# A change to a kernel

A Trainium2 kernel in Tile. Each change is traced through the code before it is run; then its result is given, and at the end why.

## The inputs

From the reference program:

~~~python
D_MODEL = 2048
BATCH = 1
SEQ = 256
DEPTH = 1
DEC_BATCH = 8
DEC_SEQ = 8
PAST_LEN = 2048
PAGE_SIZE = 128
MIX_WIDTH = D_MODEL
M_WIDTH = MIX_WIDTH // 2
M_HEADS = 4
M_DH = M_WIDTH // M_HEADS
G_WIDTH = MIX_WIDTH // 2
G_HEADS = 4
G_DK = G_WIDTH // 2 // G_HEADS
G_DV = G_WIDTH // G_HEADS
G_LOWRANK = 16
GLA_NORMALIZER = 16.0
D_FF = 11 * D_MODEL // 4
CONV_W = 3
CHUNK = 128
EPS = 1e-6
NEG_BIG = -1e30
kernel_name = "hybrid_mlstm_gla_convffn_step"
_drawn_inputs = setup_inputs
def setup_inputs(seed: int = 0) -> dict:
    key = jax.random.key(seed)
    ks = jax.random.split(key, 32)
    n_in = sum(_in_sizes())
    nrm = jax.random.normal
    f32 = jnp.float32
    return {
        "x_prompt": nrm(ks[0], (BATCH, SEQ, D_MODEL), f32),
        "x_sample": nrm(ks[1], (DEC_BATCH, DEC_SEQ, D_MODEL), f32),
        "state_mlstm_C": 0.05 * nrm(ks[2], (DEPTH, DEC_BATCH, M_HEADS, M_DH, M_DH), f32),
        "state_mlstm_n": 0.05 * nrm(ks[3], (DEPTH, DEC_BATCH, M_HEADS, M_DH), f32),
        "state_mlstm_m": nrm(ks[4], (DEPTH, DEC_BATCH, M_HEADS), f32),
        "state_gla_S": 0.05 * nrm(ks[5], (DEPTH, DEC_BATCH, G_HEADS, G_DK, G_DV), f32),
        "state_ffn_conv": nrm(ks[6], (DEPTH, DEC_BATCH, CONV_W - 1, D_FF), f32),
        "w_in": nrm(ks[7], (DEPTH, D_MODEL, n_in), f32) * D_MODEL ** -0.5,
        "mlstm_i_bias": 0.1 * nrm(ks[8], (DEPTH, M_HEADS), f32),
        "mlstm_f_bias": 3.0 + 0.5 * nrm(ks[9], (DEPTH, M_HEADS), f32),
        "gla_alpha_up": nrm(ks[10], (DEPTH, G_LOWRANK, G_HEADS * G_DK), f32) * G_LOWRANK ** -0.5,
        "gla_alpha_bias": 0.01 * nrm(ks[11], (DEPTH, G_HEADS * G_DK), f32),
        "mlstm_head_norm_w": 1.0 + 0.05 * nrm(ks[12], (DEPTH, M_WIDTH), f32),
        "gla_head_norm_w": 1.0 + 0.05 * nrm(ks[13], (DEPTH, G_WIDTH), f32),
        "w_branch_a": nrm(ks[14], (DEPTH, M_WIDTH, D_MODEL), f32) * M_WIDTH ** -0.5,
        "w_branch_b": nrm(ks[15], (DEPTH, G_WIDTH, D_MODEL), f32) * G_WIDTH ** -0.5,
        "w_out": nrm(ks[16], (DEPTH, D_MODEL, D_MODEL), f32) * D_MODEL ** -0.5,
        "norm_mix_w": 1.0 + 0.05 * nrm(ks[17], (DEPTH, D_MODEL), f32),
        "norm_ffn_w": 1.0 + 0.05 * nrm(ks[18], (DEPTH, D_MODEL), f32),
        "ffn_w_up": nrm(ks[19], (DEPTH, D_MODEL, D_FF), f32) * D_MODEL ** -0.5,
        "ffn_w_gate": nrm(ks[20], (DEPTH, D_MODEL, D_FF), f32) * D_MODEL ** -0.5,
        "ffn_conv_w": nrm(ks[21], (DEPTH, CONV_W, D_FF), f32) * CONV_W ** -0.5,
        "ffn_conv_b": 0.01 * nrm(ks[22], (DEPTH, D_FF), f32),
        "ffn_w_down": nrm(ks[23], (DEPTH, D_FF, D_MODEL), f32) * D_FF ** -0.5,
        "final_norm_w": 1.0 + 0.05 * nrm(ks[24], (D_MODEL,), f32),
    }
def setup_inputs(seed=0):
    import zlib
    import numpy as np
    out = dict(_drawn_inputs(seed))
    spreads = {}
    factors = {'gla_alpha_bias': 8.0,
     'mlstm_head_norm_w': 3.758,
     'gla_head_norm_w': 3.235,
     'ffn_conv_b': 8.0}
    for name, (base, spread) in spreads.items():
        noise = np.random.default_rng([zlib.crc32(name.encode()), seed]).standard_normal(out[name].shape)
        drawn = base * np.exp(spread * noise) if base else spread * noise
        out[name] = __import__('jax').numpy.asarray(drawn.astype(out[name].dtype))
    for name, factor in factors.items():
        out[name] = (out[name] * factor).astype(out[name].dtype)
    return out
~~~

## The kernel

This version passes the check below. Parts that the changes do not touch are left out, as marked.

~~~python
from contextlib import ExitStack
import concourse.bass as bass
import concourse.tile as tile
from concourse import mybir
from concourse.masks import make_identity
from concourse._compat import with_exitstack
F32 = mybir.dt.float32
F32R = mybir.dt.float32r
U8 = mybir.dt.uint8
AF = mybir.ActivationFunctionType
ALU = mybir.AluOpType
PSUM = bass.MemoryType.PSUM
P = 128
DM = 2048
NK = DM // P
T = 256
B = 8
S = 8
NS = B * S
N = T + NS
H = 4
DH = 256
DK = 128
DV = 256
DFF = 5632
NF = DFF // P
EPS = 1e-6
RAW = 4
NWARM = 8
BIG = 3.0e38
C_MQ, C_MK, C_MV, C_MO = 0, 1024, 2048, 3072
C_MI, C_MF = 4096, 4100
C_GQ, C_GK, C_GV, C_GR = 4104, 4616, 5128, 6152
C_AL, C_GA, C_GB = 7176, 7192, 9240
TOK = ((0, 128), (128, 128), (256, 64))
@with_exitstack
def step_kernel(ctx: ExitStack, tc: tile.TileContext, a: dict):
    nc = tc.nc
    cp = ctx.enter_context(tc.tile_pool(name="cp", bufs=1))
    tmps = ctx.enter_context(tc.tile_pool(name="tmps", bufs=8))
    ring = ctx.enter_context(tc.tile_pool(name="ring", bufs=3))
    ps = ctx.enter_context(tc.tile_pool(name="ps", bufs=4, space=PSUM))
    def big():
        return ps.tile([P, 512], F32, tag="big", name="big")
    def mx(name="mx"):
        return ps.tile([P, 512], F32, tag="mx", name=name)
    def tmp(name):
        return tmps.tile([P, N], F32, tag="tmp", name=name)
    w_in = a["w_in"][0]
    def weights(src, kc, mc, halves=1, tiles=None):
        raw = ring.tile([P, kc, mc * P], F32, tag="raw", name="raw", bufs=RAW)
        nc.sync.dma_start(raw, src.rearrange("(k p) c -> p k c", p=P))
        hi, lo = tiles or [ring.tile([P, kc, mc * P], F32R, tag=t, name=t, bufs=3) for t in ("wh", "wl")]
        for i in range(halves):
            ks = slice(i * kc // halves, (i + 1) * kc // halves)
            nc.scalar.activation(hi[:, ks], raw[:, ks], AF.Copy)
            nc.vector.tensor_tensor(lo[:, ks], raw[:, ks], hi[:, ks].bitcast(F32), op=ALU.subtract)
        return hi, lo
    def mm3(out, wh, wl, xh, xl, first, last):
        head = nc.tensor.matmul(out, wh, xh, start=first, stop=False)
        nc.tensor.matmul(out, wh, xl, start=False, stop=False)
        nc.tensor.matmul(out, wl, xh, start=False, stop=last)
        return head
    def part_product(out, w, c0, k0, nk, xh, xl, parts=None):
        kc = min(4, nk - k0)
        hi, lo = parts or weights(w[k0 * P:(k0 + kc) * P, c0:c0 + 256], kc, 2)
        for m in range(2):
            for kk in range(kc):
                k = k0 + kk
                head = mm3(out[m][:, :N], hi[:, kk, m * P:(m + 1) * P], lo[:, kk, m * P:(m + 1) * P],
                           xh[k], xl[k], k == 0, k == nk - 1)
        return head
    def product(w, c0, rows, xh, xl, heads=None):
        out = [big(), big()]
        for k0 in range(0, rows // P, 4):
            head = part_product(out, w, c0, k0, rows // P, xh, xl)
            if heads is not None:
                heads.append(head)
        return out
    ident = cp.tile([P, P], F32, name="ident")
    make_identity(nc, ident)
    ones = cp.tile([P, P], F32, name="ones")
    nc.vector.memset(ones, 1.0)
    onesr = cp.tile([P, P], F32R, name="onesr")
    nc.vector.memset(onesr.bitcast(F32), 1.0)
    epsc = cp.tile([P, 1], F32, name="epsc")
    nc.gpsimd.memset(epsc, EPS)
    onec = cp.tile([P, 1], F32, name="onec")
    nc.vector.memset(onec, 1.0)
    mhalf = cp.tile([P, 3], F32, name="mhalf")
    nc.gpsimd.memset(mhalf, -0.5)
    warm = cp.tile([P, 1], F32, name="warm")
    nc.scalar.activation(warm, onec, AF.Copy)
    def warmup(n):
        pw = mx("mx0")
        for _ in range(n):
            nc.tensor.matmul(pw[:, 0:P], ones, ones, start=True, stop=True)
    vecT = cp.tile([P, 52], F32, name="vecT")
    cwT = cp.tile([P, 2, 88], F32, name="cwT")
    rstd_bc = cp.tile([P, N], F32, name="rstd_bc")
    ibias = cp.tile([P, 1], F32, name="ibias")
    dram = ctx.enter_context(tc.tile_pool(name="dram", bufs=1, space=bass.MemoryType.DRAM))
    xT_d = [dram.tile([P, 4, N], F32, name=f"xTd{c}") for c in range(4)]
    def pool(name, bufs, side=None):
        p = tc.tile_pool(name=name, bufs=bufs, side=side, reuse_waits="tile")
        return p, p.__enter__()
    h_pool, hp = pool("hp", 1, "right")
    hH = [hp.tile([P, N], F32R, name=f"hH{k}") for k in range(NK)]
    hL = [hp.tile([P, N], F32R, name=f"hL{k}") for k in range(NK)]
    mg_pool, mg = pool("mg", 1)
    def evac_scaled(dst, pt, scale):
        nc.vector.scalar_tensor_tensor(dst, pt[:, :N], scale, rstd_bc, op0=ALU.mult, op1=ALU.mult)
    with tc.tile_pool(name="st", bufs=1) as st:
        vrow = st.tile([P, 3, P], F32, name="vrow")
        nmr = st.tile([16, P], F32, name="nmr")
        nc.scalar.dma_start(nmr, a["norm_mix_w"].rearrange("o (k p) -> (o k) p", p=P))
        nmw = st.tile([P, 16], F32, name="nmw")
        xn = st.tile([P, 3, DM], F32, name="xn")
        xT = [st.tile([P, 4, N], F32, name=f"xT{c}") for c in range(4)]
        gq_ps = [big(), big()]
        gk_ps = [big(), big()]
        gb5 = mg.tile([P, 5, N], F32, name="gb5")
        alup = mg.tile([P, 512], F32R, name="alup")
        alur = gb5.rearrange("p h n -> p (h n)")[:, 0:512]
        nc.gpsimd.memset(alur, 0.0)
        def x_load(c0, c1):
            nc.sync.dma_start(xn[0:64, 2, c0:c1], a["x_sample"].rearrange("b t c -> (b t) c")[:, c0:c1])
            nc.sync.dma_start(xn[:, 0:2, c0:c1], a["x_prompt"][0].rearrange("(b p) c -> p b c", p=P)[:, :, c0:c1])
        def w_tiles():
            return [ring.tile([P, 4, 256], F32, tag="raw", name="raw", bufs=RAW)] +                    [ring.tile([P, 4, 256], F32R, tag=t, name=t, bufs=3) for t in ("wh", "wl")]
        def w_fetch(w, c0, c, k0=0, k1=4):
            return nc.sync.dma_start(w[0][:, k0:k1], w_in[(4 * c + k0) * P:(4 * c + k1) * P, c0:c0 + 256]
                              .rearrange("(k p) c -> p k c", p=P))
        def w_split(w, ks):
            raw, hi, lo = (t[:, ks] for t in w)
            nc.scalar.activation(hi, raw, AF.Copy)
            nc.vector.tensor_tensor(lo, raw, hi.bitcast(F32), op=ALU.subtract)
        def x_turns(ks):
            pts = [mx("mx2") for _ in ks]
            for js in ((0, 1), (2,)):
                for k, pt in zip(ks, pts):
                    for j in js:
                        nc.tensor.transpose(pt[:, j * P:(j + 1) * P], xn[:, j, k * P:(k + 1) * P], ident)
            return pts
        def x_hi(k, pt):
            nc.scalar.activation(hH[k], pt[:, :N], AF.Copy, scale=nmw[:, k:k + 1])
        def x_lo(k, pt):
            nc.vector.scalar_tensor_tensor(hL[k], pt[:, :N], nmw[:, k:k + 1], hH[k].bitcast(F32),
                                           op0=ALU.mult, op1=ALU.subtract)
        def x_keep(k, pt):
            nc.vector.tensor_copy(xT[k // 4][:, k % 4], pt[:, :N])
        def rows(out, w, k):
            for m in range(2):
                mm3(out[m][:, :N], w[1][:, k % 4, m * P:(m + 1) * P], w[2][:, k % 4, m * P:(m + 1) * P],
                    hH[k], hL[k], k == 0, k == NK - 1)
        with tc.manual_schedule(engines={nc.tensor.engine, nc.scalar.engine, nc.vector.engine, nc.sync.engine}):
            pv = mx("mx1")
            warmup(NWARM - 2)
            nc.tensor.transpose(pv[:, :16], nmr, ident[0:16, 0:16])
            warmup(2)
            for c in range(4):
                nc.vector.memset(xn[64:128, 2, c * 512:(c + 1) * 512], 0.0)
            nc.vector.tensor_copy(nmw, pv[:, :16])
            x_load(0, 256)
            wq, wk_ = w_tiles(), w_tiles()
            w_fetch(wq, C_GQ, 0, 0, 2)
# ... lines 167 to 170 left out
            x_load(512, 1024)
            pts = x_turns((0,)) + x_turns((1,))
            warmup(2)
            for k0 in (0, 2):
                for k in (k0, k0 + 1):
                    x_hi(k, pts[k])
                    x_lo(k, pts[k])
# ... lines 178 to 181 left out
                for k in (k0, k0 + 1):
                    x_keep(k, pts[k])
# ... lines 184 to 187 left out
            sums = st.tile([P, 3, 3], F32, name="sums")
            nc.vector.memset(sums, DM / 3.0)
            junk = st.tile([P, DM // 2], F32, name="junk")
            def x_squares(c):
                c0, c1 = ((0, 512), (512, 1536), (1536, 2048))[c]
                for j, (t0, tn) in enumerate(TOK):
                    nc.scalar.activation(junk[:tn, 0:c1 - c0], xn[:tn, j, c0:c1], AF.Square,
                                         accum_out=sums[:tn, j, c:c + 1])
            for c in range(4):
# ... lines 197 to 200 left out
                if c < 2:
                    x_load(512 * c + 1024, 512 * c + 1536)
                if c == 2:
                    for r in (16, 48, 80, 112):
                        nc.sync.dma_start(alur[r:r + 16], a["gla_alpha_up"][0])
                pts = []
                for k in range(4):
                    if c == 0 and k < 2:
                        continue
                    if c:
                        rows(gk_ps, wk_, 4 * c + k)
                    n = k - 2 if c == 0 else k
                    if c < 3 and n < 2:
                        pts += x_turns((4 * c + 4 + 2 * n, 4 * c + 5 + 2 * n))
                        for i in (2 * n, 2 * n + 1):
                            x_hi(4 * c + 4 + i, pts[i])
                            x_lo(4 * c + 4 + i, pts[i])
                        if c == 0:
                            w_split(nq, slice(2 * n, 2 * n + 2))
                        elif n == 0:
                            w_split(nq, slice(0, 4))
                            if c == 2:
                                x_squares(2)
                                rs = mg.tile([P, 5], F32, name="rs")
                                nc.vector.tensor_reduce(rs[:, 0:3], sums, axis=mybir.AxisListType.X, op=ALU.add)
                                nc.vector.tensor_scalar(rs[:, 0:3], rs[:, 0:3], 1.0 / DM, EPS, op0=ALU.mult, op1=ALU.add)
                                with tc.high_priority():
                                    nc.gpsimd.tensor_tensor(rs[:, 0:3], rs[:, 0:3], mhalf, op=ALU.pow)
                    if c == 0:
                        rows(gk_ps, wk_, k)
                    if c == 3 and k == 1:
# ... lines 232 to 235 left out
                if c < 3:
                    w_split(nk, slice(0, 4))
                    if c < 2:
                        x_squares(c)
                    else:
                        lh = [st.tile([P, P], F32, name=f"lh{j}") for j in range(3)]
                        for j in range(3):
                            spread = nc.vector.tensor_scalar(lh[j], ones, rs[:, j:j + 1], None, op0=ALU.mult)
                    for k in range(4):
                        x_keep(4 * c + 4 + k, pts[k])
                    for k in range(4):
                        rows(gq_ps, nq, 4 * c + 4 + k)
                    wk_ = nk
            gq, gk = (mg.tile([P, 2, N], F32, tag=t, name=t) for t in ("gq", "gk"))
# ... lines 250 to 255 left out
        with tc.issue_after(spread.ins):
            for c in range(4):
                nc.gpsimd.dma_start(xT_d[c], xT[c])
# ... lines 259 to 269 left out
        pv = mx("mx4")
# ... lines 271 to 278 left out
    def cw(j, c):
        return cwT[:, j // 2, (j % 2) * 44 + c:(j % 2) * 44 + c + 1]
    rows_d = dram.tile([4, 456], F32, name="rows")
    v_d = [dram.tile([P, 4, 256], F32, name=f"vd{i}") for i in range(8)]
    rs_d = dram.tile([64, 1], F32, name="rsd")
    hn_d = [dram.tile([P, 4, 160], F32, name=f"hn{i}") for i in range(8)]
    with tc.tile_pool(name="mc", bufs=1, reuse_waits="tile") as mc, \
            tc.tile_pool(name="wk", bufs=2, reuse_waits="tile") as wk:
        def w320(name):
            return wk.tile([P, N], F32, tag="w320", name=name, bufs=8)
        def srows(t):
            return t.rearrange("p (q y) -> p q y", q=4)[:, :, 0:16].rearrange("p q (g t) -> p g q t", t=S)
        segmask = mg.tile([P, N], F32, name="segmask")
# ... lines 292 to 296 left out
        pmask = mc.tile([P, 448], F32, name="pmask")
        nc.gpsimd.memset(pmask, 0.0)
        for c0 in (0, 256):
# ... lines 300 to 309 left out
        i16 = mc.tile([P, 16], F32, name="i16")
# ... lines 311 to 316 left out
        bm = mc.tile([P, 4], F32, name="bm")
        nc.gpsimd.tensor_tensor(bm, i16[:, 0:4], i16[:, 4:8], op=ALU.add)
        qz = mc.tile([P, 2, 272], F32, name="qz")
# ... lines 320 to 323 left out
        for h in (64, 32, 16, 8, 4, 2, 1):
# ... lines 325 to 331 left out
            m8 = mg.tile([P, 2, 64], U8, name=f"lvl{h}")
# ... lines 333 to 335 left out
        dg8 = mg.tile([P, 2, P], U8, name="dg8")
        nc.gpsimd.tensor_copy(dg8[:, 0], ident)
        nc.gpsimd.tensor_copy(dg8[:, 1], ident)
        galS = mc.tile([P, N], F32R, name="galS")
        mp9 = mc.tile([4, 9], F32, name="mp9")
# ... lines 341 to 345 left out
        graw = ring.tile([P, NK, 24], F32, tag="raw", name="graw", bufs=RAW)
        wv = w_in.rearrange("(k p) c -> p k c", p=P)
        nc.gpsimd.dma_start(graw[:, :, 0:8], wv[:, :, C_MI:C_MI + 8])
        nc.gpsimd.dma_start(graw[:, :, 8:24], wv[:, :, C_AL:C_AL + 16])
        pg = big()
        for k0 in range(0, NK, 8):
            raw = graw[:, k0:k0 + 8]
            wg = ring.tile([P, 8, P], F32R, tag="wh", name="wh", bufs=3)
# ... lines 354 to 362 left out
        galT = mg.tile([P, N], F32, name="galT")
# ... lines 364 to 367 left out
        fi = wk.tile([P, 456], F32, tag="bc", name="fi", bufs=2)[:, 0:N]
# ... lines 369 to 384 left out
        gw = mc.tile([96, N], F32, name="gw")
        me = mc.tile([4, 9], F32, name="me")
        cols = mc.tile([P, 3, 96], F32, name="cols")
        n0T = mc.tile([P, 2, 32], F32, name="n0T")
        def decays():
            nc.scalar.activation(gb5, gb5, AF.Exp)
            nc.scalar.activation(gb5, gb5, AF.Ln, bias=onec)
            scanned(0)
        def scanned(h):
            nc.vector.scalar_tensor_tensor(gx[h], gx[h], 0.0, gb[h], op0=ALU.min, op1=ALU.subtract)
            nc.vector.tensor_tensor_scan(gb[h], segmask, gx[h], initial=0.0, op0=ALU.mult, op1=ALU.add)
        def head_gates():
# ... lines 397 to 408 left out
            R1 = wk.tile([P, 512], F32, tag="AT", name="R1")[0:4, 0:456]
# ... lines 410 to 448 left out
        nT = mc.tile([P, 2, 36], F32, name="nT")
        asp = mc.tile([P, 2, P], F32R, name="asp")
        nc.gpsimd.memset(asp.bitcast(F32), 0.0)
        vH, vL, vs = (mc.tile([P, 2, 264], F32R, name=t)[:, :, 0:258] for t in ("vH", "vL", "vs"))
        for t, one in ((vH, 1.0), (vL, 0.0), (vs[0:64], 1.0), (vs[64:128], 0.0)):
            nc.gpsimd.memset(t[:, :, 256:258].bitcast(F32), one)
        def proj2(tag, c0, scale, heads=None):
            t = mg.tile([P, 2, N], F32, tag=tag, name=tag, bufs=1)
            for m, pt in enumerate(product(w_in, c0, DM, hH, hL, heads)):
                evac_scaled(t[:, m], pt, scale)
            return t
        def proj1(dst, c0, scale):
            pt = big()
            for k0 in (0, 8):
                hi, lo = weights(w_in[k0 * P:(k0 + 8) * P, c0:c0 + P], 8, 1)
                for kk in range(8):
                    k = k0 + kk
                    mm3(pt[:, :N], hi[:, kk], lo[:, kk], hH[k], hL[k], k == 0, k == NK - 1)
            evac_scaled(dst, pt, scale)
        def quads(name):
            t = w320(name)[:, 0:256]
            return t, t.rearrange("p (g r x) -> p g r x", g=2, r=4)
        def tok4(t):
            return t.rearrange("p (g x) -> p g x", g=2).unsqueeze(2).broadcast_to([P, 2, 4, 32])
        def turn(pairs):
            (dst, src), *rest = pairs
            first = nc.tensor.transpose(dst, src, ident)
            with tc.issue_after(first.ins):
                for dst, src in rest:
                    nc.tensor.transpose(dst, src, ident)
        def natural_pairs(pa, src):
            return [(pa[:, j * 256 + m * P:j * 256 + (m + 1) * P], src[:, m, j * P:(j + 1) * P])
                    for m in (1, 0) for j in range(2)]
        def natural(src):
            pa = mx("mx7")
            turn(natural_pairs(pa, src))
            return pa
        def turned(i, c0, heads=None):
            vt = wk.tile([P, 640], F32, tag="v", name="vt", bufs=1)
            vp = vt[:, 0:512].rearrange("p (b j m f) -> p m j b f", b=4, j=2, m=2)
            vq = vt[:, 512:640].rearrange("p (g m f) -> p m g f", g=2, m=2)
            for m, pt in enumerate(product(w_in, c0, DM, hH, hL, heads)):
                nc.vector.transpose(vp[:, m], pt[:, 0:T].rearrange("p (j b f) -> p j b f", j=2, b=4))
                nc.vector.transpose(vq[:, m], pt[:, T:N].rearrange("p (g f) -> p g f", g=2))
            nc.gpsimd.dma_start(v_d[i][:, :, 0:128], vt[:, 0:512].rearrange("p (b c) -> p b c", b=4))
            nc.gpsimd.dma_start(v_d[i][:, :, 128:256], vt[:, 512:640].unsqueeze(1).broadcast_to([P, 4, 128]))
        def fetched(i, behind):
            vn = tmps.tile([P, 4, 256], F32, tag="hn", name="vn", bufs=1)
            with tc.issue_after(behind.ins):
                for b in range(4):
                    nc.sync.dma_start(vn[32 * b:32 * b + 32], v_d[i][:, b].rearrange("(i t) c -> t i c", t=32))
            return vn
# ... lines 501 to 517 left out
        def sample_values(pi, A, w):
            for g in range(2):
                Ag = A[32 * g:32 * g + 32, 32 * g:32 * g + 32].rearrange("p (q t) -> p q t", t=S)
                def quad(r):
                    return asp[32 * r:32 * r + 32, g].rearrange("p (q y) -> p q y", q=4)[:, :, 8 * g:8 * g + 8]
                for r in (g, g + 2):
                    nc.scalar.activation(quad(r), Ag, AF.Copy)
                for r in (1 - g, 3 - g):
                    nc.vector.tensor_tensor(quad(r), Ag, quad(g).bitcast(F32), op=ALU.subtract)
            for g in range(2):
                nc.tensor.matmul(pi[:, 0:w], asp[:, g], vs[:, g, 0:w], start=False, stop=(g == 1))
        def numerators(name, A, vn, w):
            vH, vL = vn
            AH = wk.tile([P, 384], F32R, tag="AH", name="AH", bufs=1)
            AL = wk.tile([P, 384], F32R, tag="AL", name="AL", bufs=1)
            nc.scalar.activation(AH, A[:, 0:384], AF.Copy)
            nc.vector.tensor_tensor(AL, A[:, 0:384], AH.bitcast(F32), op=ALU.subtract)
            for blocks in (((0, 0),), ((0, P), (1, T))):
                po = mx(name)
                terms = [(x[:, c:c + P], v[:, j, 0:w]) for j, c in blocks for x, v in ((AH, vH), (AH, vL), (AL, vH))]
                for i, (x, v) in enumerate(terms):
                    nc.tensor.matmul(po[:, 0:w], x, v, start=(i == 0), stop=(i == len(terms) - 1))
                yield po
        def normed(po, head, floor=None):
            sc = wk.tile([P, 3, 4], F32, tag="sc", name="sc")
# ... lines 543 to 556 left out
            hs = wk.tile([P, 768], F32, tag="hs", name="hs", bufs=1)
# ... lines 558 to 569 left out
        def outer(out, kn, vn, w):
            for j in range(2):
                for i, (k_, v_) in enumerate(((kn[0], vn[0]), (kn[0], vn[1]), (kn[1], vn[0]))):
                    nc.tensor.matmul(out, k_[:, j], v_[:, j, 0:w], start=(i == 0 and j == 0), stop=(i == 2 and j == 1))
        def stacked(src, w):
            ks = wk.tile([P, 512], F32R, tag="ks", name="ks", bufs=1)
            nc.scalar.activation(ks[:, 0:w], src, AF.Copy)
            for r in (32, 96):
                nc.vector.tensor_tensor(ks[r:r + 32, 0:w], src[r:r + 32], ks[r:r + 32, 0:w].bitcast(F32), op=ALU.subtract)
            return ks[:, 0:w].bitcast(F32)
        def inter(qs, state, w):
            nd = qs.shape[1]
            for d in range(nd):
                nc.vector.tensor_copy(qzv[:, d, :, :, 0:S], qs[:, d].rearrange("p (g q t) -> p g q t", g=2, q=4))
            pi = mx("mxi")
            for g in range(2):
                for d in range(nd):
                    for r in range(4):
                        c0 = (4 * g + r) * 32
                        nc.tensor.matmul(pi[32 * r:32 * r + 32, 0:w], qz[:, d, c0:c0 + 32], state(4 * g + r, d),
                                         start=(g == 0 and d == 0), stop=False)
            return pi
        def gla_head(h, q, k, v, heads):
            def held(i):
                return tc.issue_after(heads[i].ins) if h == 0 else ExitStack()
            st0 = wk.tile([P, B, DV + 4], F32, tag="state", name="S0", bufs=3)[:, :, 0:DV]
# ... lines 596 to 600 left out
            AT = wk.tile([P, 512], F32, tag="AT", name="AT")
# ... lines 602 to 604 left out
            pr = wk.tile([P, 2, N], F32R, tag="kH", name="pr", bufs=1).rearrange("p d n -> p (d n)")[:, 0:480].bitcast(F32)
# ... lines 606 to 612 left out
            prH, prL = (wk.tile([P, 2, N], F32R, tag=t, name="pr" + t, bufs=1).rearrange("p d n -> p (d n)")[:, 0:480]
# ... lines 614 to 633 left out
                    def view(t):
                        return t[:, :w].rearrange("p (b x t) -> p b x t", x=2, t=hh)
# ... lines 636 to 673 left out
            qe = wk.tile([P, 1, 64], F32, tag="qe", name="qe", bufs=1)
# ... lines 675 to 689 left out
            ebe = wk.tile([P, B], F32, tag="ebe", name="ebe")
# ... lines 691 to 693 left out
            kH, kL = (wk.tile([P, 2, 256], F32R, tag=t, name=t, bufs=1)[:, :, 0:P] for t in ("knH", "knL"))
# ... lines 695 to 700 left out
            sp = wk.tile([P, 512], F32, tag="AT", name="sp")
            nc.scalar.copy(sp[:, 0:256], pS[:, 0:256])
            nc.gpsimd.dma_start(a["o_S_p"][0, 0, h], sp[:, 0:256])
            for b0 in range(0, B, 4):
                km = wk.tile([P, 512], F32R, tag="km", name="km")
# ... lines 706 to 719 left out
        def mlstm_head(h, q, k, v, behind, heads):
            c0t = []
            for half in range(2):
                t = wk.tile([P, 4, 2, DH + 4], F32, tag="state", name="C0", bufs=3)
# ... lines 724 to 730 left out
            kH, kL = (wk.tile([P, 2, 256], F32R, tag=t, name=t, bufs=1) for t in ("knH", "knL"))
# ... lines 732 to 735 left out
            qp, kp = ([wk.tile([P, 2, N], F32R, tag=t + i, name=t + i, bufs=1) for i in "HL"] for t in ("q", "k"))
# ... lines 737 to 742 left out
            bc = wk.tile([P, 456], F32, tag="bc", name="bc", bufs=2)
            nc.gpsimd.dma_start(bc, rows_d[h:h + 1].broadcast_to([P, 456]))
            D = wk.tile([P, 512], F32, tag="AT", name="D")
# ... lines 746 to 753 left out
            qi = wk.tile([P, 2, 64], F32, tag="qi", name="qi", bufs=1)
            nc.vector.tensor_tensor(qi, q[:, :, T:], bc[:, N:N + 64].unsqueeze(1).broadcast_to([P, 2, 64]), op=ALU.mult)
            dec = wk.tile([P, B], F32, tag="dec", name="dec")
# ... lines 757 to 765 left out
            for d in range(2):
# ... lines 767 to 770 left out
                ksum = wk.tile([P, B], F32, tag="ksum", name="ksum")
# ... lines 772 to 791 left out
            co = wk.tile([P, 512], F32, tag="AT", name="co")
# ... lines 793 to 799 left out
            for b0 in range(0, B, 2):
                km = wk.tile([P, 512], F32R, tag="km", name="km")
# ... lines 802 to 815 left out
        for h in range(H):
            if h == 2:
                gq, gk = (mg.tile([P, 2, N], F32, tag=t, name=t) for t in ("gq", "gk"))
# ... lines 819 to 850 left out
    for i, tag in enumerate(("gq", "gk", "q", "k"), 8):
        y2 = mg.tile([P, 2, N], F32R, tag=tag, name=f"y{i}", bufs=1)
        yH[i], yL[i] = y2[:, 0], y2[:, 1]
    for i in (12, 13, 14, 15, 0, 1, 2, 3, 4, 5, 6, 7):
        yH[i] = yp.tile([P, N], F32R, name=f"yH{i}")
        yL[i] = yp.tile([P, N], F32R, name=f"yL{i}")
    def split(dH, dL, src):
        nc.scalar.activation(dH, src, AF.Copy)
        nc.vector.tensor_tensor(dL, src, dH.bitcast(F32), op=ALU.subtract)
    for br, c0 in ((1, C_GR), (0, C_MO)):
        for j in range(4):
            hn = tmps.tile([P, 4, 256], F32, tag="hn", name="hn", bufs=1)[:, :, 0:160]
# ... lines 863 to 878 left out
    mH = [mp.tile([P, N], F32R, name=f"mH{i}") for i in range(16)]
    mL = [mp.tile([P, N], F32R, name=f"mL{i}") for i in range(16)]
    wa, wb, wo = a["w_branch_a"][0], a["w_branch_b"][0], a["w_out"][0]
    for j in range(8):
        acc = []
# ... lines 884 to 900 left out
    x2p = [xp.tile([P, 384], F32, name=f"x2_{k}") for k in range(NK)]
    x2 = [t[:, 0:N] for t in x2p]
    for k in range(NK):
        nc.gpsimd.memset(x2p[k][:, N:384], 0.0)
        nc.gpsimd.dma_start(x2[k], xT_d[k // 4][:, k % 4])
    rstd2 = xp.tile([P, N], F32, name="rstd2")
    sacc = xp.tile([P, N], F32, name="sacc")
    pq = mx("mx25")
    for j in range(8):
        for m, pt in enumerate(product(wo, 256 * j, DM, mH, mL)):
# ... lines 911 to 923 left out
    nc.scalar.activation(rstd2, rstd2, AF.Exp, scale=-0.5)
    m_pool.__exit__(None, None, None)
    f_pool, fp = pool("fp", 1)
    conv0 = fp.tile([P, 704], F32, name="conv0")
    conv1 = fp.tile([P, 18, NF], F32, name="conv1")
    c0src = a["state_ffn_conv"][0].rearrange("b j (c p) -> (b j c) p", p=P)
    with tc.tile_pool(name="c0", bufs=2, side="right", reuse_waits="tile") as c0p:
        for i in range(6):
            r0, rn = i * P, min(P, 704 - i * P)
            cr = c0p.tile([P, P], F32, tag="cr", name="cr")
# ... lines 934 to 941 left out
    yn = yo.tile([P, 3, DM], F32, name="yn")
    wu, wg, wd = a["ffn_w_up"][0], a["ffn_w_gate"][0], a["ffn_w_down"][0]
    LU = T + 2 + B * (S + 2)
    for p0, pn in ((0, 8), (8, 8), (16, 8), (24, 8), (32, 12)):
        last = p0 + pn == NF
        aH, aL = [], []
        for c0 in range(p0, p0 + pn, 2):
            gel = []
            for m, pt in enumerate(product(wu, c0 * P, DM, hH, hL)):
                c = c0 + m
                u = tp.tile([P, LU], F32, tag="u", name="u")
# ... lines 953 to 960 left out
                uc = tp.tile([P, LU], F32, tag="uc", name="uc")
# ... lines 962 to 967 left out
            for m, pt in enumerate(product(wg, c0 * P, DM, hH, hL)):
# ... lines 969 to 974 left out
                xh = ap.tile([P, N], F32R, tag="aH", name="aH")
                xl = ap.tile([P, N], F32R, tag="aL", name="aL")
# ... lines 977 to 979 left out
        if last:
            cv = conv1.rearrange("p r c -> p (r c)")
            for i in range(7):
# ... lines 983 to 985 left out
                ct = tp.tile([P, P], F32, tag="ct", name="ct")
# ... lines 987 to 992 left out
        if last:
            h_pool.__exit__(None, None, None)
            ts_pool, ts = pool("ts", 1, "right")
            fbc = ts.tile([P, DM], F32, name="fbc")
            nc.gpsimd.dma_start(fbc, a["final_norm_w"].rearrange("(o c) -> o c", o=1).broadcast_to([P, DM]))
            ss = ts.tile([P, 3, 4], F32, name="ss")
            rs = ts.tile([P, 3], F32, name="rs")
            tsw = []
        nw = pn - 2 if last else pn
        for j in range(8):
# ... lines 1003 to 1005 left out
            if last and j % 2:
                cb = j // 2
                tsw.append(weights(wd[(NF - 2) * P:NF * P, cb * 512:(cb + 1) * 512], 2, 4,
                                   tiles=[ts.tile([P, 2, 512], F32R, name=f"tw{x}{cb}") for x in "hl"]))
    aS = [ts.tile([P, P], F32R, name=f"aS{i}") for i in range(2)]
# ... lines 1011 to 1014 left out
    ysv = a["o_y_s"].rearrange("b t c -> (b t) c")
    def rows_of(cb, t0):
        b = (mx("mx28") if t0 != 0 else big())
        for kk in range(4):
            nc.tensor.matmul(b[:, kk * P:(kk + 1) * P], x2p[4 * cb + kk][:, t0:t0 + P], ident,
                             is_transpose=True, start=(kk == 0), stop=False)
        return b
    def squares(src, j, cb, tn):
        junk = ts.tile([P, 512], F32, tag="junk", name="junk", bufs=2)
        nc.scalar.activation(junk[:tn], src, AF.Square, accum_out=ss[:tn, j, cb:cb + 1])
    def scale(j, tn):
        r = rs[:tn, j:j + 1]
        nc.vector.tensor_reduce(r, ss[:tn, j, 0:3], axis=mybir.AxisListType.X, op=ALU.add)
        nc.vector.tensor_scalar(r, r, 1.0 / DM, EPS, op0=ALU.mult, op1=ALU.add)
        nc.vector.scalar_tensor_tensor(r, ss[:tn, j, 3:4], 1.0 / DM, r, op0=ALU.mult, op1=ALU.add)
        nc.gpsimd.tensor_tensor(r, r, mhalf[:tn, 0:1], op=ALU.pow)
        return r
    def cols_of(cb):
        return slice(cb * 512, (cb + 1) * 512)
    for cb in range(4):
# ... lines 1035 to 1040 left out
        s1 = ts.tile([64, 512], F32, tag="s1", name="s1", bufs=2)
        nc.scalar.copy(s1, b[64:128])
        xs = yn[0:64, 2, cols_of(cb)]
# ... lines 1044 to 1046 left out
    for cb in range(4):
        xs = yn[0:64, 2, cols_of(cb)]
# ... lines 1049 to 1052 left out
        t0 = j * P
        bs = []
        for cb in range(4):
# ... lines 1056 to 1067 left out
        for cb in ((0, 2, 1, 3) if j else range(4)):
# ... lines 1069 to 1082 left out
TCKW = dict(schedule_with_timeline_sim=True)
_INS = ["x_prompt", "x_sample", "state_mlstm_C", "state_mlstm_n", "state_mlstm_m", "state_gla_S",
# ... lines 1085 to 1088 left out
_OUTS = [("o_y_p", (1, T, DM)), ("o_y_s", (B, S, DM)),
# ... lines 1090 to 1093 left out
def kernel(**inputs):
# ... lines 1095 to 1099 left out
    for name in _INS:
        arrays["in_" + name] = np.ascontiguousarray(inputs[name])
        a[name] = nc.dram_tensor("in_" + name, arrays["in_" + name].shape, F32, kind="ExternalInput").ap()
    for name, shape in _OUTS:
        a[name] = nc.dram_tensor(name, shape, F32, kind="ExternalOutput").ap()
# ... lines 1105 to 1109 left out
~~~

## The check

Each version is built for the chip and then run in the instruction-level simulator with its race detector on. The run must end, and the outputs must be finite and agree with the reference within bounds. A version can fail by a data race, a semaphore race, a deadlock, NaN or inf, wrong values, a read of memory that it has not written, or a refusal by the build. The simulator fills memory that was never written with NaN and refuses most reads of bytes that still belong to an earlier tile. Tile gives a tile its slot at its first write; tiles of one tag take their slots in the order in which the code first writes them, while other ready work may be reordered; a deadlock over slots is found when the kernel is built.

## Change 1, to the kernel above

~~~diff
--- before.py
+++ after.py
@@ -47,9 +47,17 @@
     def tmp(name):
         return tmps.tile([P, N], F32, tag="tmp", name=name)
     w_in = a["w_in"][0]
-    def weights(src, kc, mc, halves=1, tiles=None):
+    def of_rows(w, k0, k1, c0, c1):
+        r = w[k0 * P:k1 * P, c0:c1]
+        if w is w_in and k0 >= 4:
+            c = k0 // 4
+            return w[4 * c * P:4 * (c + 1) * P, c0:c1].rearrange("(p k) c -> p k c", p=P)[:, k0 - 4 * c:k1 - 4 * c]
+        return r.rearrange("(k p) c -> p k c", p=P)
+    def weights(srcs, kc, mc, halves=1, tiles=None):
         raw = ring.tile([P, kc, mc * P], F32, tag="raw", name="raw", bufs=RAW)
-        nc.sync.dma_start(raw, src.rearrange("(k p) c -> p k c", p=P))
+        n = kc // len(srcs)
+        for i, src in enumerate(srcs):
+            nc.sync.dma_start(raw[:, i * n:(i + 1) * n], src)
         hi, lo = tiles or [ring.tile([P, kc, mc * P], F32R, tag=t, name=t, bufs=3) for t in ("wh", "wl")]
         for i in range(halves):
             ks = slice(i * kc // halves, (i + 1) * kc // halves)
@@ -63,7 +71,7 @@
         return head
     def part_product(out, w, c0, k0, nk, xh, xl, parts=None):
         kc = min(4, nk - k0)
-        hi, lo = parts or weights(w[k0 * P:(k0 + kc) * P, c0:c0 + 256], kc, 2)
+        hi, lo = parts or weights([of_rows(w, k0, k0 + kc, c0, c0 + 256)], kc, 2)
         for m in range(2):
             for kk in range(kc):
                 k = k0 + kk
@@ -100,7 +108,7 @@
     rstd_bc = cp.tile([P, N], F32, name="rstd_bc")
     ibias = cp.tile([P, 1], F32, name="ibias")
     dram = ctx.enter_context(tc.tile_pool(name="dram", bufs=1, space=bass.MemoryType.DRAM))
-    xT_d = [dram.tile([P, 4, N], F32, name=f"xTd{c}") for c in range(4)]
+    xT_d = [dram.tile([4 * P, N], F32, name=f"xTd{c}") for c in range(4)]
     def pool(name, bufs, side=None):
         p = tc.tile_pool(name=name, bufs=bufs, side=side, reuse_waits="tile")
         return p, p.__enter__()
@@ -112,10 +120,12 @@
         nc.vector.scalar_tensor_tensor(dst, pt[:, :N], scale, rstd_bc, op0=ALU.mult, op1=ALU.mult)
     with tc.tile_pool(name="st", bufs=1) as st:
         vrow = st.tile([P, 3, P], F32, name="vrow")
-        nmr = st.tile([16, P], F32, name="nmr")
-        nc.scalar.dma_start(nmr, a["norm_mix_w"].rearrange("o (k p) -> (o k) p", p=P))
         nmw = st.tile([P, 16], F32, name="nmw")
-        xn = st.tile([P, 3, DM], F32, name="xn")
+        nc.scalar.dma_start(nmw[:, 0:4], a["norm_mix_w"][0, 0:512].rearrange("(k p) -> p k", p=P))
+        nc.scalar.dma_start(nmw[:, 4:16].rearrange("p (c k) -> p c k", k=4),
+                            a["norm_mix_w"][0, 512:DM].rearrange("(c p k) -> p c k", c=3, p=P))
+        xn = st.tile([P, 3, 512], F32, name="xn")
+        xq = [None] + [st.tile([P, 10, P], F32, name=f"xq{c}") for c in (1, 2, 3)]
         xT = [st.tile([P, 4, N], F32, name=f"xT{c}") for c in range(4)]
         gq_ps = [big(), big()]
         gk_ps = [big(), big()]
@@ -128,9 +138,17 @@
             nc.sync.dma_start(xn[:, 0:2, c0:c1], a["x_prompt"][0].rearrange("(b p) c -> p b c", p=P)[:, :, c0:c1])
         def w_tiles():
             return [ring.tile([P, 4, 256], F32, tag="raw", name="raw", bufs=RAW)] +                    [ring.tile([P, 4, 256], F32R, tag=t, name=t, bufs=3) for t in ("wh", "wl")]
+        def q_load(c):
+            for q in range(4):
+                cs = slice(512 * c + P * q, 512 * c + P * (q + 1))
+                nc.sync.dma_start(xq[c][32 * q:32 * q + 32, 0:8],
+                                  a["x_prompt"][0].rearrange("(b j) c -> j b c", j=32)[:, :, cs])
+        def q_sample(eng, c):
+            xs = a["x_sample"].rearrange("b t c -> (b t) c").rearrange("(g j) c -> j g c", j=32)
+            for q in range(4):
+                eng.dma_start(xq[c][32 * q:32 * q + 32, 8:10], xs[:, :, 512 * c + P * q:512 * c + P * (q + 1)])
         def w_fetch(w, c0, c, k0=0, k1=4):
-            return nc.sync.dma_start(w[0][:, k0:k1], w_in[(4 * c + k0) * P:(4 * c + k1) * P, c0:c0 + 256]
-                              .rearrange("(k p) c -> p k c", p=P))
+            return nc.sync.dma_start(w[0][:, k0:k1], of_rows(w_in, 4 * c + k0, 4 * c + k1, c0, c0 + 256))
         def w_split(w, ks):
             raw, hi, lo = (t[:, ks] for t in w)
             nc.scalar.activation(hi, raw, AF.Copy)
@@ -142,25 +160,22 @@
                     for j in js:
                         nc.tensor.transpose(pt[:, j * P:(j + 1) * P], xn[:, j, k * P:(k + 1) * P], ident)
             return pts
-        def x_hi(k, pt):
-            nc.scalar.activation(hH[k], pt[:, :N], AF.Copy, scale=nmw[:, k:k + 1])
-        def x_lo(k, pt):
-            nc.vector.scalar_tensor_tensor(hL[k], pt[:, :N], nmw[:, k:k + 1], hH[k].bitcast(F32),
+        def x_turn(k):
+            nc.vector.transpose(xT[k // 4][:, k % 4].rearrange("p (b j) -> p b j", j=32),
+                                xq[k // 4].rearrange("p b (i k) -> p k b i", k=4)[:, k % 4])
+        def x_hi(k, x):
+            nc.scalar.activation(hH[k], x, AF.Copy, scale=nmw[:, k:k + 1])
+        def x_lo(k, x):
+            nc.vector.scalar_tensor_tensor(hL[k], x, nmw[:, k:k + 1], hH[k].bitcast(F32),
                                            op0=ALU.mult, op1=ALU.subtract)
-        def x_keep(k, pt):
-            nc.vector.tensor_copy(xT[k // 4][:, k % 4], pt[:, :N])
         def rows(out, w, k):
             for m in range(2):
                 mm3(out[m][:, :N], w[1][:, k % 4, m * P:(m + 1) * P], w[2][:, k % 4, m * P:(m + 1) * P],
                     hH[k], hL[k], k == 0, k == NK - 1)
         with tc.manual_schedule(engines={nc.tensor.engine, nc.scalar.engine, nc.vector.engine, nc.sync.engine}):
-            pv = mx("mx1")
-            warmup(NWARM - 2)
-            nc.tensor.transpose(pv[:, :16], nmr, ident[0:16, 0:16])
-            warmup(2)
-            for c in range(4):
-                nc.vector.memset(xn[64:128, 2, c * 512:(c + 1) * 512], 0.0)
-            nc.vector.tensor_copy(nmw, pv[:, :16])
+            warmup(NWARM)
+            nc.vector.memset(xn[64:128, 2], 0.0)
+            q_sample(nc.scalar, 1)
             x_load(0, 256)
             wq, wk_ = w_tiles(), w_tiles()
             w_fetch(wq, C_GQ, 0, 0, 2)
@@ -168,83 +183,86 @@
             x_load(256, 512)
             w_fetch(wq, C_GQ, 0, 2, 4)
             w_fetch(wk_, C_GK, 0, 2, 4)
-            x_load(512, 1024)
+            q_load(1)
+            for c in (2, 3):
+                q_sample(nc.gpsimd, c)
             pts = x_turns((0,)) + x_turns((1,))
             warmup(2)
             for k0 in (0, 2):
                 for k in (k0, k0 + 1):
-                    x_hi(k, pts[k])
-                    x_lo(k, pts[k])
+                    x_hi(k, pts[k][:, :N])
+                    x_lo(k, pts[k][:, :N])
                     w_split(wq, slice(k, k + 1))
                     rows(gq_ps, wq, k)
                 for k in (k0, k0 + 1):
                     w_split(wk_, slice(k, k + 1))
                 for k in (k0, k0 + 1):
-                    x_keep(k, pts[k])
+                    nc.vector.tensor_copy(xT[0][:, k], pts[k][:, :N])
                 if k0 == 0:
                     rows(gk_ps, wk_, 0)
                     pts += x_turns((2,)) + x_turns((3,))
                     rows(gk_ps, wk_, 1)
-            sums = st.tile([P, 3, 3], F32, name="sums")
+            sums = st.tile([P, 3], F32, name="sums")
             nc.vector.memset(sums, DM / 3.0)
-            junk = st.tile([P, DM // 2], F32, name="junk")
-            def x_squares(c):
-                c0, c1 = ((0, 512), (512, 1536), (1536, 2048))[c]
-                for j, (t0, tn) in enumerate(TOK):
-                    nc.scalar.activation(junk[:tn, 0:c1 - c0], xn[:tn, j, c0:c1], AF.Square,
-                                         accum_out=sums[:tn, j, c:c + 1])
+            junk = st.tile([P, 512], F32, name="junk")
+            sq = st.tile([P, 4, N], F32, name="sq")
+            acc = st.tile([P, 4, N], F32, name="acc")
+            rs = mg.tile([P, 5], F32, name="rs")
+            nc.vector.memset(rs[:, 0:3], 1.0)
             for c in range(4):
                 if c < 3:
                     nq, nk = w_tiles(), w_tiles()
                     w_fetch(nq, C_GQ, c + 1)
                     last_fetch = w_fetch(nk, C_GK, c + 1)
-                if c < 2:
-                    x_load(512 * c + 1024, 512 * c + 1536)
-                if c == 2:
-                    for r in (16, 48, 80, 112):
-                        nc.sync.dma_start(alur[r:r + 16], a["gla_alpha_up"][0])
-                pts = []
+                    if c < 2:
+                        q_load(c + 2)
+                    else:
+                        for r in (16, 48, 80, 112):
+                            nc.sync.dma_start(alur[r:r + 16], a["gla_alpha_up"][0])
+                    ks = range(4 * c + 4, 4 * c + 8)
+                    xs = [xT[c + 1][:, k % 4] for k in ks]
+                    for i, k in enumerate(ks):
+                        x_turn(k)
+                        x_hi(k, xs[i])
+                        if i:
+                            x_lo(k - 1, xs[i - 1])
+                    x_lo(k, xs[3])
+                    w_split(nq, slice(0, 4))
+                    if c == 0:
+                        for j, (t0, tn) in enumerate(TOK):
+                            nc.scalar.activation(junk[:tn], xn[:tn, j], AF.Square, accum_out=sums[:tn, j:j + 1])
+                        nc.vector.tensor_scalar(sums, sums, 1.0 / DM, EPS, op0=ALU.mult, op1=ALU.add)
+                    nc.scalar.activation(sq, xT[c + 1], AF.Square)
+                    part = acc[:, 0:2] if c == 0 else acc[:, 2:4]
+                    nc.gpsimd.tensor_tensor(part, sq[:, 0:2], sq[:, 2:4], op=ALU.add)
+                    if c == 1:
+                        nc.gpsimd.tensor_tensor(acc[:, 0:2], acc[:, 0:2], part, op=ALU.add)
                 for k in range(4):
-                    if c == 0 and k < 2:
-                        continue
-                    if c:
+                    if c or k >= 2:
                         rows(gk_ps, wk_, 4 * c + k)
-                    n = k - 2 if c == 0 else k
-                    if c < 3 and n < 2:
-                        pts += x_turns((4 * c + 4 + 2 * n, 4 * c + 5 + 2 * n))
-                        for i in (2 * n, 2 * n + 1):
-                            x_hi(4 * c + 4 + i, pts[i])
-                            x_lo(4 * c + 4 + i, pts[i])
-                        if c == 0:
-                            w_split(nq, slice(2 * n, 2 * n + 2))
-                        elif n == 0:
-                            w_split(nq, slice(0, 4))
-                            if c == 2:
-                                x_squares(2)
-                                rs = mg.tile([P, 5], F32, name="rs")
-                                nc.vector.tensor_reduce(rs[:, 0:3], sums, axis=mybir.AxisListType.X, op=ALU.add)
-                                nc.vector.tensor_scalar(rs[:, 0:3], rs[:, 0:3], 1.0 / DM, EPS, op0=ALU.mult, op1=ALU.add)
-                                with tc.high_priority():
-                                    nc.gpsimd.tensor_tensor(rs[:, 0:3], rs[:, 0:3], mhalf, op=ALU.pow)
-                    if c == 0:
-                        rows(gk_ps, wk_, k)
-                    if c == 3 and k == 1:
+                    if c == 3 and k == 2:
                         pr = mx("mx3")
                         for j, (t0, tn) in enumerate(TOK):
                             nc.tensor.matmul(pr[:, t0:t0 + tn], lh[j][:tn], ident[:tn, :tn], start=True, stop=True)
                         nc.vector.tensor_copy(rstd_bc, pr[:, :N])
                 if c < 3:
                     w_split(nk, slice(0, 4))
-                    if c < 2:
-                        x_squares(c)
-                    else:
-                        lh = [st.tile([P, P], F32, name=f"lh{j}") for j in range(3)]
-                        for j in range(3):
-                            spread = nc.vector.tensor_scalar(lh[j], ones, rs[:, j:j + 1], None, op0=ALU.mult)
-                    for k in range(4):
-                        x_keep(4 * c + 4 + k, pts[k])
                     for k in range(4):
                         rows(gq_ps, nq, 4 * c + 4 + k)
+                        if c == 2 and k == 2:
+                            pv = mx("mx1")
+                            for j, (t0, tn) in enumerate(TOK):
+                                for i in range(4):
+                                    nc.tensor.matmul(pv[:tn, j:j + 1], acc[:, i, t0:t0 + tn], ones[:, 0:1],
+                                                     start=(i == 0), stop=(i == 3))
+                            for t0, tn, js in ((0, P, slice(0, 2)), (T, 64, slice(2, 3))):
+                                nc.vector.scalar_tensor_tensor(rs[:tn, js], pv[:tn, js], 1.0 / DM, sums[:tn, js],
+                                                               op0=ALU.mult, op1=ALU.add)
+                            with tc.high_priority():
+                                nc.gpsimd.tensor_tensor(rs[:, 0:3], rs[:, 0:3], mhalf, op=ALU.pow)
+                            lh = [st.tile([P, P], F32, name=f"lh{j}") for j in range(3)]
+                            for j in range(3):
+                                spread = nc.vector.tensor_scalar(lh[j], ones, rs[:, j:j + 1], None, op0=ALU.mult)
                     wk_ = nk
             gq, gk = (mg.tile([P, 2, N], F32, tag=t, name=t) for t in ("gq", "gk"))
             for m in range(2):
@@ -255,7 +273,7 @@
             nc.vector.tensor_tensor(alup[96:128], alur[96:128], alup[96:128].bitcast(F32), op=ALU.subtract)
         with tc.issue_after(spread.ins):
             for c in range(4):
-                nc.gpsimd.dma_start(xT_d[c], xT[c])
+                nc.gpsimd.dma_start(xT_d[c].rearrange("(p k) n -> p k n" if c else "(k p) n -> p k n", p=P), xT[c])
         with tc.issue_after(last_fetch.ins):
             nc.sync.dma_start(ibias[0:4], a["mlstm_i_bias"].rearrange("o h -> h o"))
             nc.sync.dma_start(ibias[32:36], a["mlstm_f_bias"].rearrange("o h -> h o"))
@@ -344,9 +362,9 @@
         for r in range(4):
             nc.gpsimd.dma_start(rs[32 * r:32 * r + 32, 3:5], rs_d.rearrange("(g x) o -> x (g o)", g=2))
         graw = ring.tile([P, NK, 24], F32, tag="raw", name="graw", bufs=RAW)
-        wv = w_in.rearrange("(k p) c -> p k c", p=P)
-        nc.gpsimd.dma_start(graw[:, :, 0:8], wv[:, :, C_MI:C_MI + 8])
-        nc.gpsimd.dma_start(graw[:, :, 8:24], wv[:, :, C_AL:C_AL + 16])
+        for k in range(0, NK, 4):
+            nc.gpsimd.dma_start(graw[:, k:k + 4, 0:8], of_rows(w_in, k, k + 4, C_MI, C_MI + 8))
+            nc.gpsimd.dma_start(graw[:, k:k + 4, 8:24], of_rows(w_in, k, k + 4, C_AL, C_AL + 16))
         pg = big()
         for k0 in range(0, NK, 8):
             raw = graw[:, k0:k0 + 8]
@@ -460,7 +478,7 @@
         def proj1(dst, c0, scale):
             pt = big()
             for k0 in (0, 8):
-                hi, lo = weights(w_in[k0 * P:(k0 + 8) * P, c0:c0 + P], 8, 1)
+                hi, lo = weights([of_rows(w_in, k, k + 4, c0, c0 + P) for k in (k0, k0 + 4)], 8, 1)
                 for kk in range(8):
                     k = k0 + kk
                     mm3(pt[:, :N], hi[:, kk], lo[:, kk], hH[k], hL[k], k == 0, k == NK - 1)
@@ -902,7 +920,7 @@
     x2 = [t[:, 0:N] for t in x2p]
     for k in range(NK):
         nc.gpsimd.memset(x2p[k][:, N:384], 0.0)
-        nc.gpsimd.dma_start(x2[k], xT_d[k // 4][:, k % 4])
+        nc.gpsimd.dma_start(x2[k], xT_d[k // 4][(k % 4) * P:(k % 4 + 1) * P])
     rstd2 = xp.tile([P, N], F32, name="rstd2")
     sacc = xp.tile([P, N], F32, name="sacc")
     pq = mx("mx25")
@@ -1005,7 +1023,7 @@
                 nc.vector.tensor_tensor(x2[k], pt[:, :N], x2[k], op=ALU.add)
             if last and j % 2:
                 cb = j // 2
-                tsw.append(weights(wd[(NF - 2) * P:NF * P, cb * 512:(cb + 1) * 512], 2, 4,
+                tsw.append(weights([of_rows(wd, NF - 2, NF, cb * 512, (cb + 1) * 512)], 2, 4,
                                    tiles=[ts.tile([P, 2, 512], F32R, name=f"tw{x}{cb}") for x in "hl"]))
     aS = [ts.tile([P, P], F32R, name=f"aS{i}") for i in range(2)]
     aH, aL = aH[nw:], aL[nw:]
~~~

### Trace

1. Hunks in order.
- `of_rows` is added, and `weights` takes a list of sources; tags raw/wh/wl keep their shapes.
- `part_product` passes `[of_rows(...)]`.
- `xT_d[c]` becomes DRAM `[512, N]`.
- `nmr` goes; `nmw` is loaded by two DMAs. `xn` shrinks to `[P, 3, 512]`, and `xq[1..3]` `[P, 10, P]` are added.
- `q_load` and `q_sample` are added; `w_fetch` goes through `of_rows`.
- `x_turn` (VectorE 32×32 transpose) is added; `x_hi`/`x_lo` take a source; `x_keep` goes.
- The prologue changes: warmup, memset, `q_sample` on the scalar and gpsimd queues.
- The square sums use `sums`, `sq`, `acc`, `rs`, and bank `pv` of tag mx.
- The `xT_d` store, `graw`, `proj1`, the `x2` load and the `wd` call are adapted.

2. Which channel does partition p hold after `x_turn`? `q_load` puts at `xq[c][32q+j, b, f]` the value x[32b+j, 512c+128q+f]; `q_sample` fills b = 8, 9 with sample rows 32g+j. The input view `"p b (i k) -> p k b i"` picks f = 4i+k. A 32×32 block transpose gives out[32q+i, b, j] = x[32b+j, 512c+128q+4i+k], which is channel 512c+4p+k with p = 32q+i. For c=1, p=33, k=2 the channel is 512+134: q=1, i=1, f=6, that is 128+6 = 134. Token column 32b+j reaches 32·9+31 = 319. The layout is (p k) for chunks 1 to 3 and natural (k p) for chunk 0.

3. Do the weights follow the same permutation? `of_rows(w_in, 4, 8, ...)` views rows 512..1023 as `"(p k) c -> p k c"`, so tile k, partition p is row 512+4p+k, equal to step 2. `k0 = 0` takes the natural branch. `part_product` steps by 4, so no slice crosses a chunk. `proj1` gives two sources with n = 8 // 2 = 4 and bases 0/4, then 8/12. `graw` loops k = 0, 4, 8, 12 over both column groups. The test `w is w_in` holds where the printed calls pass `w_in` itself; for `wu`, `wg`, `wo` it is false, and those products use later, naturally ordered operands. The gate-projection call sites (lines 863-878, 884-900) are left out and carry no verdict.

4. Is the norm weight aligned? `nmw[:, 0:4]` is "(k p)". `nmw[:, 4:16]` viewed as (c k) takes "(c p k)", so column 4+4c+k holds element 512+512c+4p+k. This agrees. A last DMA dimension that steps costs descriptors, as the Trainium skill's DMA page says of strided last dims, and does not change bytes. Every column 0..15 is written before `x_hi` reads it.

5. Does the residual come back in natural order? The store views `xT_d[c]` as "(p k) n" for c ≥ 1, so DRAM row 4p+k holds channel 512c+4p+k; c = 0 uses "(k p) n". The load takes rows (k%4)·128 to +128, which are natural channels. All 512 rows are written, and Tile tracks the read after the write on the DRAM tile.

6. Is anything read before it is written? `xq`: partition groups q = 0..3, blocks 0:8 by sync, 8:10 by scalar for c=1 and gpsimd for c=2, 3; complete. `xn`: rows 64:128 of block 2 are zeroed, rows 0:64 are loaded in columns 0:256 and 256:512; `x_turns` is now called only for k = 0..3, so its columns end at 512. `xT[0]` comes from the four copies, the others from `x_turn`. `sums[64:128, 2]` holds DM/3 from the memset and `rs[64:128, 2]` holds 1.0, so the pow over `rs[:, 0:3]` sees set, positive values. The other `rs` columns have their own later writers.

7. Does the square sum cover each channel once? Chunk 0: ACT Square over `xn` with `accum_out`, then times 1/DM plus EPS into `sums`. At c=0 `acc[:, 0:2]` gets chunk 1's pair sums. At c=1 `acc[:, 2:4]` gets chunk 2, then `acc[:, 0:2]` adds it. At c=2 `acc[:, 2:4]` is overwritten with chunk 3. The matmul sums i = 0..3 over 128 partitions: chunks 1+2 plus 3, once each. The in-place add reads and writes identical addresses. `sq` has one copy; the next ACT Square is held until GpSimd has read it, by Tile's tracking. GpSimd operands are all SBUF.

8. Does the `pv` bank accumulate properly? Three groups share one bank, in columns 0, 1, 2, each finished before the next `start`. The Trainium skill's PSUM page says `first_mm` clears bits and not data, so column 0 keeps its sum when j=1 starts; and no closed group is added to later. Group j=2 writes 64 partitions, and the read takes `pv[:64, 2:3]`. Columns 0:2 are read on 128. Only one input of the `scalar_tensor_tensor` is PSUM.

9. Do tag slots cycle? mx order: warm, pt0, pt1, warm, pt2, pt3, `pv`, `pr`. pt2 takes the first warm slot; pt3 takes the second warm's, which only the matmuls of `warmup(2)` touch, issued before `x_turns((3,))` and dependent on no later PE work. `pv` and `pr` come after those. wh/wl, 3 slots: wq, wk_, nq, then nk at c=0 needs wq's, last read by `rows(gq_ps, wq, 3)`, already issued. At c=1 nq needs the first wk_, read by gk rows up to 3 at c=0. At c=2 nq needs c=0's nk, read by gk rows 4 to 7 in c=1, which PE issues before c=2's split. raw, 4 slots: c=1's fetch waits only on the wq split.

10. Can the in-order streams lock around the statistic? PE at c=2: gk rows 8..11, gq rows 12..14, then `pv`, needing `acc`. `acc` needs ACT's Square, emitted before the nk split. VectorE's `rs` op follows the nk split and waits on `pv`; GpSimd pow follows; `lh` follows; PE reads `lh` at c=3, k=2, after gk rows 12..14, whose nk was split earlier. No edge points back. The removed `nmr` transpose took its wait with it, and `nmw` now carries a DMA wait instead.

11. Space of `st`: the altered old tiles total 24576+4096+512 = 29184 B; the new ones 6144+15360+2048+5120+5120 = 33792 B, about 4.6 KiB more. The printed pools alive then are roughly cp 4, tmps 14, ring 40, hp 40, mg 24 and st 58 KiB, about 180 against 208 KiB, so the margin absorbs it. mc and wk open after `st` closes.

12. Operand legality: is a step-4 input legal for `nc.vector.transpose`? It is fp32, input and output both `[P, 10, 32]`, same start partition; `turned` already transposes fp32 views of several blocks, though with unit inner step. The Trainium skill does not state a contiguity rule here; an element step in a later dimension is an ordinary access pattern on its SBUF page. The fp32 matmul with `ones[:, 0:1]` has one moving column, not float32r, and writes fp32.

13. Forecast: no fault was met. The riskiest new access is the strided `x_turn`, whose permutation is closed by `of_rows` with "(p k) c -> p k c" and the matching `nmw` view. What remains is the strided transpose's acceptance and the omitted call sites. The version should pass.

Verdict before the run: it passes the check (chance of passing: 80 in 100).

### Result

The version passed the check.

## Why change 1 passed

A near version read memory that it had not written, or went out of bounds:

~~~text
RuntimeError: Attempt to read data for sbuf tensor xq2_141 (id: 53) accessed memory that's partially uninitialized
~~~

From that version to this one:

~~~diff
--- before.py
+++ after.py
@@ -185,4 +185,6 @@
             w_fetch(wk_, C_GK, 0, 2, 4)
             q_load(1)
+            for c in (2, 3):
+                q_sample(nc.gpsimd, c)
             pts = x_turns((0,)) + x_turns((1,))
             warmup(2)
@@ -245,4 +247,5 @@
                         nc.vector.tensor_copy(rstd_bc, pr[:, :N])
                 if c < 3:
+                    w_split(nk, slice(0, 4))
                     for k in range(4):
                         rows(gq_ps, nq, 4 * c + 4 + k)
@@ -261,5 +264,4 @@
                             for j in range(3):
                                 spread = nc.vector.tensor_scalar(lh[j], ones, rs[:, j:j + 1], None, op0=ALU.mult)
-                    w_split(nk, slice(0, 4))
                     wk_ = nk
             gq, gk = (mg.tile([P, 2, N], F32, tag=t, name=t) for t in ("gq", "gk"))
@@ -270,6 +272,4 @@
             nc.scalar.activation(alup, alur, AF.Copy)
             nc.vector.tensor_tensor(alup[96:128], alur[96:128], alup[96:128].bitcast(F32), op=ALU.subtract)
-        for c in (2, 3):
-            q_sample(nc.gpsimd, c)
         with tc.issue_after(spread.ins):
             for c in range(4):
~~~

The weakest point is the order of writers and reader on `xq[2]` and `xq[3]`. `x_turn` reads all ten blocks of a tile. Blocks 0:8 come from `q_load`, blocks 8:10 only from `q_sample`. The line that keeps it right is `q_sample(nc.gpsimd, c)` under `for c in (2, 3):`, placed directly after `q_load(1)`. It stands in the code before the first `x_turn` of chunk 2, at c=1, and of chunk 3, at c=2, so Tile can record a write before each read and make the transpose wait for it.

The near version puts the same two calls after the manual schedule, behind every `x_turn`. Then `q_load(2)` has written blocks 0:8 when chunk 2 is turned, while 8:10 have no earlier writer to wait for. The message fits: `xq2` is "partially uninitialized". It names the tile but not the reading instruction; that the reader is `x_turn` at c=1 is likely. `xq1` is filled by `q_sample(nc.scalar, 1)` early in both versions.

The deciding rule comes from the code and the message: a write coded after a read cannot supply that read. The moved `w_split(nk, slice(0, 4))` touches no `xq` bytes and has no part in this fault.

On a chip. No chip run of this version is shown, and a pass in the simulator leaves that open.

The trace in hindsight. Step 6 decides it, but only in part: it lists the writers of `xq` as "complete" without placing the gpsimd `q_sample` before the `x_turn` at c=1, the very order the near version broke.

Step 9 is false at "c=1's fetch waits only on the wq split": c=1 fetches two raw tiles, the fifth and sixth of four slots, so `nk` also waits on the split of the first `wk_`. Step 11 is false at "about 4.6 KiB more": 33792 - 29184 = 4608 B, which is 4.5 KiB.

Step 3's "later, naturally ordered operands" rests partly on left-out lines, and step 11's mg figure is an estimate. The pass settles step 12's doubt on the strided transpose for the build and simulator only.

To carry over. When a change fills one tile from several DMAs, check for each part that its write stands in the code before the first read of the whole tile, not merely that some write exists.
